# Expert-row gather of the PEER stage: separate transfers for the u and v tables, each with its own completion semaphores

A Trainium2 kernel in raw Bass, reviewed for correctness before it was run.

## The reference

~~~python
import math
import jax
import jax.numpy as jnp
from jax import lax
import numpy as np
D_MODEL = 1024
BATCH = 1
SEQ = 1024
DEPTH = 1
CHUNK = 64
HEAD_DIM = 64
SB_HEADS = 8
SB_WIDTH = SB_HEADS * HEAD_DIM
SW_Q_HEADS = 8
SW_KV_HEADS = 2
SW_GROUP = SW_Q_HEADS // SW_KV_HEADS
SW_WIDTH = SW_Q_HEADS * HEAD_DIM
SW_KV_WIDTH = SW_KV_HEADS * HEAD_DIM
WINDOW = 128
WINDOW_CHUNKS = WINDOW // CHUNK
Q_BLOCK = 128
N_BRANCH = 2
IN_WIDTH = 3 * SB_WIDTH + SW_WIDTH + 2 * SW_KV_WIDTH + N_BRANCH * D_MODEL
IN_SPLITS = (SB_WIDTH, 2 * SB_WIDTH, 3 * SB_WIDTH,
             3 * SB_WIDTH + SW_WIDTH,
             3 * SB_WIDTH + SW_WIDTH + SW_KV_WIDTH,
             3 * SB_WIDTH + SW_WIDTH + 2 * SW_KV_WIDTH,
             3 * SB_WIDTH + SW_WIDTH + 2 * SW_KV_WIDTH + D_MODEL)
PEER_HEADS = 8
PEER_NKEYS = 128
PEER_EXPERTS = PEER_NKEYS * PEER_NKEYS
PEER_QDIM = 256
PEER_HALF = PEER_QDIM // 2
PEER_TOPK = 16
PEER_BLOCK = 128
RMS_EPS = 1e-6
kernel_name = 'hybrid_sb_swa_peer_adaln_block'
def _rmsnorm(x, g):
    xf = x.astype(jnp.float32)
    y = xf * lax.rsqrt(jnp.mean(xf * xf, axis=-1, keepdims=True) + RMS_EPS)
    return (y * g.astype(jnp.float32)).astype(x.dtype)
def _modulate(h, shift, scale):
    return h * (1.0 + scale[:, None, :]) + shift[:, None, :]
def _alibi_slopes(n_heads):
    return 2.0 ** (-8.0 * jnp.arange(1, n_heads + 1, dtype=jnp.float32) / n_heads)
def stick_breaking_attention(q, k, v):
    s_len = q.shape[2]
    scale = HEAD_DIM ** -0.5
    outs = []
    for qs in range(0, s_len, Q_BLOCK):
        ke = qs + Q_BLOCK
        z = jnp.einsum('bhqd,bhkd->bhqk', q[:, :, qs:ke], k[:, :, :ke]).astype(jnp.float32) * scale
        t_pos = qs + jnp.arange(Q_BLOCK, dtype=jnp.int32)[:, None]
        s_pos = jnp.arange(ke, dtype=jnp.int32)[None, :]
        mask = s_pos < t_pos
        log_keep = jnp.where(mask, -jax.nn.softplus(z), 0.0)
        suffix = lax.cumsum(log_keep, axis=3, reverse=True) - log_keep
        attn = jnp.where(mask, jnp.exp(jax.nn.log_sigmoid(z) + suffix), 0.0)
        outs.append(jnp.einsum('bhqk,bhkd->bhqd', attn.astype(v.dtype), v[:, :, :ke]))
    return jnp.concatenate(outs, axis=2)
def sliding_window_sink_attention(q, k, v, sinks):
    b, s_len, _ = q.shape
    n_chunks = s_len // CHUNK
    band = WINDOW_CHUNKS * CHUNK
    pad = WINDOW_CHUNKS - 1
    qc = q.reshape(b, n_chunks, CHUNK, SW_KV_HEADS, SW_GROUP, HEAD_DIM)
    kc = k.reshape(b, n_chunks, CHUNK, SW_KV_HEADS, HEAD_DIM)
    vc = v.reshape(b, n_chunks, CHUNK, SW_KV_HEADS, HEAD_DIM)
    pad_cfg = ((0, 0), (pad, 0), (0, 0), (0, 0), (0, 0))
    kp = jnp.pad(kc, pad_cfg)
    vp = jnp.pad(vc, pad_cfg)
    k_band = jnp.concatenate([kp[:, w:w + n_chunks] for w in range(WINDOW_CHUNKS)], axis=2)
    v_band = jnp.concatenate([vp[:, w:w + n_chunks] for w in range(WINDOW_CHUNKS)], axis=2)
    scores = jnp.einsum('bcqhgd,bckhd->bchgqk', qc, k_band).astype(jnp.float32) * (HEAD_DIM ** -0.5)
    q_off = jnp.arange(CHUNK, dtype=jnp.int32)
    k_off = jnp.arange(band, dtype=jnp.int32) - pad * CHUNK
    dist = jnp.abs(q_off[:, None] - k_off[None, :]).astype(jnp.float32)
    slopes = _alibi_slopes(SW_Q_HEADS).reshape(SW_KV_HEADS, SW_GROUP, 1, 1)
    scores = scores - slopes * dist
    k_abs = jnp.arange(n_chunks, dtype=jnp.int32)[:, None] * CHUNK + k_off[None, :]
    valid = (k_abs >= 0)[None, :, None, None, None, :]
    scores = jnp.where(valid, scores, -jnp.inf)
    sink = jnp.broadcast_to(sinks.astype(jnp.float32).reshape(SW_KV_HEADS, SW_GROUP, 1, 1),
                            scores.shape[:-1] + (1,))
    probs = jax.nn.softmax(jnp.concatenate([scores, sink], axis=-1), axis=-1)[..., :-1]
    out = jnp.einsum('bchgqk,bckhd->bcqhgd', probs.astype(v.dtype), v_band)
    return out.reshape(b, s_len, SW_WIDTH)
def peer_ffn(h, w_q, sub_keys, expert_u, expert_v):
    b, s_len, d = h.shape
    hb = h.reshape((b * s_len) // PEER_BLOCK, PEER_BLOCK, d)
    def block(xb):
        q = (xb @ w_q).reshape(PEER_BLOCK, PEER_HEADS, 2, PEER_HALF)
        sub_s = jnp.einsum('thpc,hpnc->thpn', q, sub_keys).astype(jnp.float32)
        top_s, top_i = lax.top_k(sub_s, PEER_TOPK)
        cand_s = top_s[:, :, 0, :, None] + top_s[:, :, 1, None, :]
        cand_i = top_i[:, :, 0, :, None] * PEER_NKEYS + top_i[:, :, 1, None, :]
        best_s, best_j = lax.top_k(cand_s.reshape(PEER_BLOCK, PEER_HEADS, PEER_TOPK * PEER_TOPK), PEER_TOPK)
        experts = jnp.take_along_axis(cand_i.reshape(PEER_BLOCK, PEER_HEADS, PEER_TOPK * PEER_TOPK),
                                      best_j, axis=-1)
        gate = jax.nn.softmax(best_s, axis=-1)
        act = jax.nn.gelu(jnp.einsum('td,thkd->thk', xb, expert_u[experts]), approximate=False)
        w = (gate * act.astype(jnp.float32)).astype(xb.dtype)
        return jnp.einsum('thk,thkd->td', w, expert_v[experts])
    return lax.map(block, hb).reshape(b, s_len, d)
def setup_inputs(seed: int = 0) -> dict:
    key = jax.random.key(seed)
    ks = jax.random.split(key, 16)
    f32 = jnp.float32
    d = D_MODEL
    return {
        'x': jax.random.normal(ks[0], (BATCH, SEQ, d), f32),
        'c': jax.random.normal(ks[1], (BATCH, d), f32),
        'w_ada': jax.random.normal(ks[2], (DEPTH, d, 6 * d), f32) * d ** -0.5,
        'b_ada': jax.random.normal(ks[3], (DEPTH, 6 * d), f32) * 0.01,
        'norm1_g': 1.0 + 0.02 * jax.random.normal(ks[4], (DEPTH, d), f32),
        'w_in': jax.random.normal(ks[5], (DEPTH, d, IN_WIDTH), f32) * d ** -0.5,
        'sb_proj': jax.random.normal(ks[6], (DEPTH, SB_WIDTH, d), f32) * SB_WIDTH ** -0.5,
        'sw_proj': jax.random.normal(ks[7], (DEPTH, SW_WIDTH, d), f32) * SW_WIDTH ** -0.5,
        'sw_sinks': jax.random.normal(ks[8], (DEPTH, SW_Q_HEADS), f32),
        'w_out': jax.random.normal(ks[9], (DEPTH, d, d), f32) * d ** -0.5,
        'norm2_g': 1.0 + 0.02 * jax.random.normal(ks[10], (DEPTH, d), f32),
        'peer_wq': jax.random.normal(ks[11], (DEPTH, d, PEER_HEADS * PEER_QDIM), f32) * d ** -0.5,
        'peer_sub_keys': jax.random.normal(ks[12], (DEPTH, PEER_HEADS, 2, PEER_NKEYS, PEER_HALF), f32) * PEER_HALF ** -0.5,
        'peer_u': jax.random.normal(ks[13], (DEPTH, PEER_EXPERTS, d), f32) * d ** -0.5,
        'peer_v': jax.random.normal(ks[14], (DEPTH, PEER_EXPERTS, d), f32) * PEER_HEADS ** -0.5,
        'final_g': 1.0 + 0.02 * jax.random.normal(ks[15], (d,), f32),
    }
def reference(x, c, w_ada, b_ada, norm1_g, w_in, sb_proj, sw_proj, sw_sinks, w_out,
              norm2_g, peer_wq, peer_sub_keys, peer_u, peer_v, final_g):
    b, s_len, _ = x.shape
    for l in range(DEPTH):
        mod = jax.nn.silu(c) @ w_ada[l] + b_ada[l]
        shift1, scale1, gate1, shift2, scale2, gate2 = jnp.split(mod, 6, axis=-1)
        h = _modulate(_rmsnorm(x, norm1_g[l]), shift1, scale1)
        proj = h @ w_in[l]
        qa, ka, va, qb, kb, vb, ga, gb = jnp.split(proj, IN_SPLITS, axis=-1)
        heads = lambda t: t.reshape(b, s_len, SB_HEADS, HEAD_DIM).transpose(0, 2, 1, 3)
        y_sb = stick_breaking_attention(heads(qa), heads(ka), heads(va))
        y_sb = y_sb.transpose(0, 2, 1, 3).reshape(b, s_len, SB_WIDTH)
        y_sw = sliding_window_sink_attention(qb, kb, vb, sw_sinks[l])
        merged = jax.nn.sigmoid(ga) * (y_sb @ sb_proj[l]) + jax.nn.sigmoid(gb) * (y_sw @ sw_proj[l])
        x = x + gate1[:, None, :] * (merged @ w_out[l])
        h2 = _modulate(_rmsnorm(x, norm2_g[l]), shift2, scale2)
        x = x + gate2[:, None, :] * peer_ffn(h2, peer_wq[l], peer_sub_keys[l], peer_u[l], peer_v[l])
    return _rmsnorm(x, final_g)
_drawn_inputs = setup_inputs
def setup_inputs(seed=0):
    import zlib
    import numpy as np
    out = dict(_drawn_inputs(seed))
    spreads = {}
    factors = {'b_ada': 3.125,
     'norm1_g': 3.929,
     'sw_sinks': 187.392,
     'norm2_g': 10.487,
     'final_g': 22.541}
    for name, (base, spread) in spreads.items():
        noise = np.random.default_rng([zlib.crc32(name.encode()), seed]).standard_normal(out[name].shape)
        drawn = base * np.exp(spread * noise) if base else spread * noise
        out[name] = jnp.asarray(drawn.astype(out[name].dtype))
    for name, factor in factors.items():
        out[name] = (out[name] * factor).astype(out[name].dtype)
    return out
~~~

## The kernel before

This version passed the check below.

Parts that the change does not touch are left out, as marked.

~~~python
from contextlib import ExitStack
import numpy as np
import concourse.bass as bass
from concourse import mybir
F32 = mybir.dt.float32
U32 = mybir.dt.uint32
BF16 = mybir.dt.bfloat16
ALU = mybir.AluOpType
ACT = mybir.ActivationFunctionType
AX = mybir.AxisListType.X
P = 128
D = 1024
S = 1024
KT = D // P
NB = S // P
HALF = 512
DH = 64
SCALE = DH ** -0.5
SB_PAIRS = 4
SW_HEADS = 8
CHUNK = 64
BAND = 3 * CHUNK
HEADS = 8
NKEYS = 128
TOPK = 16
PICKS = NB * TOPK
RING = 8
EPS = 1e-6
LOWEST = -3.0e38
EXP_LN_TABLES = 6
LED = 1
HT = 0
R4 = 8192
R2 = 16384
R3 = 24576
R1 = 32768
MODS = 40960
ARENA = MODS + 6 * D
SHIFT1, SCALE1, GATE1, SHIFT2, SCALE2, GATE2 = range(6)
class Chain:
    def __init__(self, eng, sem):
        self.eng, self.sem, self.n, self.turn, self.per = eng, sem, 0, None, 0
    def __call__(self, ins):
        ins.then_inc(self.sem, 1)
        self.n += 1
        more = 0 if self.turn is None else self.turn * self.per
        self.eng.wait_ge(self.sem, more + self.n)
    def enter(self, turn, per):
        self.turn, self.per, self.at = turn, per, self.n
    def leave(self, turns):
        assert self.n - self.at == self.per, (self.n - self.at, self.per)
        self.n = self.at + turns * self.per
        self.turn = None
def apart(eng, steps):
    eng.sem_inc(steps, 1)
def lead(eng, *semaphores):
    for s in semaphores:
        eng.sem_inc(s, LED)
def load_exp_ln_tables(nc, act):
    act.add_instruction(mybir.InstLoadActFuncSet(name=nc.get_next_instruction_name(), act_func_set_id=EXP_LN_TABLES,
                                                 engine=mybir.EngineType.Activation, ins=[], outs=[]))
def stick_chunks():
    out = []
    for e in range(2):
        for s in reversed(range(NB)):
            cuts = [(HALF, S), (s * P, HALF)] if s < 4 else [(s * P, S)]
            out += [(e, s, lo, hi) for lo, hi in cuts]
    return out
def build(nc, x, c8, w_ada, b_ada, g1, g2, gf, w_sb, w_sw, sinks, w_mg, w_out, w_q, sk, uv, consts, x1_dram, out):
    with ExitStack() as ctx:
        def sb(name, shape, dt=F32):
            return ctx.enter_context(nc.sbuf_tensor(name, shape, dt))
        def sem(name):
            return ctx.enter_context(nc.semaphore(name))
        arena = sb("arena", [P, ARENA])
        ident = sb("ident", [P, P])
        tri = sb("tri", [P, P])
        negones = sb("negones", [P, P])
        ident_b = sb("ident_b", [P, P], BF16)
        unseen_b = sb("unseen_b", [P, P], BF16)
        iota16 = sb("iota16", [P, TOPK])
        big = sb("big", [P, 2048])
        stats = sb("stats", [P, 32])
        sink_row = sb("sink_row", [P, SW_HEADS])
        small = sb("small", [P, 64])
        pb = ctx.enter_context(nc.psum_tensor("pb", [P, 8, HALF], F32))
        def at(off, n):
            return arena[:, off:off + n]
        def mod(v):
            return at(MODS + v * D, D)
        def rows(off, a, b):
            return at(off, a * b).rearrange("p (a b) -> p a b", a=a)
        hT = rows(HT, KT, S)
        dve_steps = sem("dve_steps")
        pool_steps = sem("pool_steps")
        in_small = sem("in_small")
        in_consts = sem("in_consts")
        in_rows = sem("in_rows")
        in_bias = sem("in_bias")
        in_x = sem("in_x")
        in_ada = [sem(f"in_ada{i}") for i in range(4)]
        in_wsb = sem("in_wsb")
        in_wsw = sem("in_wsw")
        sig_c = sem("sig_c")
        c_wide = sem("c_wide")
        ada_mm = sem("ada_mm")
        ada_act = sem("ada_act")
        ada_dve = sem("ada_dve")
        sq_done = sem("sq_done")
        rinv = sem("rinv")
        rstd_done = sem("rstd_done")
        h_done = sem("h_done")
        tr_done = sem("tr_done")
        tr_act = sem("tr_act")
        tr_dve = sem("tr_dve")
        dve_own = sem("dve_own")
        wada = rows(R4, 4, 4096)
        cb = rows(R1, KT, P)
        brow = arena[0:1, R1 + 1024:R1 + 1024 + 6 * D]
        xt = rows(R3, NB, D)
        chain_at = [0]
        TABLE = SW_HEADS * BAND
        DVE_HALVES = (2, 3, 8, 9)
# ... lines 124 to 126 left out
        with nc.Block() as block:
            @block.sync
            def _(sp):
                sp.dma_start(small[:, 0:KT], c8).then_inc(in_small, 16)
                sp.dma_start(brow, b_ada).then_inc(in_bias, 16)
                for j in range(4):
                    sp.dma_start(wada[:, j, :], w_ada[j].rearrange("p k n -> p (k n)")).then_inc(in_ada[j % 4], 16)
                    if j == 1:
                        sp.dma_start(xt, x.rearrange("(b p) d -> p b d", p=P)).then_inc(in_x, 16)
                sp.dma_start(mod(SCALE1), g1.partition_broadcast(P)).then_inc(in_rows, 16)
                sp.dma_start(mod(SCALE2), g2.partition_broadcast(P)).then_inc(in_rows, 16)
                sp.dma_start(sink_row[:], sinks.partition_broadcast(P)).then_inc(in_rows, 16)
                for j in range(4, 12):
                    sp.wait_ge(ada_mm, j - 3)
                    sp.dma_start(wada[:, j % 4, :], w_ada[j].rearrange("p k n -> p (k n)")).then_inc(in_ada[j % 4], 16)
                sp.wait_ge(ada_mm, 9)
                sp.dma_start(at(R4, 3072), w_sb[0]).then_inc(in_wsb, 16)
                sp.wait_ge(ada_mm, 12)
                sp.dma_start(at(R2, 6144), w_sw).then_inc(in_wsw, 16)
            @block.gpsimd
            def _(pool):
                pool.dma_start(ident[:], consts[:, 0:P]).then_inc(in_consts, 16)
                pool.dma_start(tri[:], consts[:, P:2 * P]).then_inc(in_consts, 16)
                pool.dma_start(iota16[:], consts[:, 2 * P:2 * P + TOPK]).then_inc(in_consts, 16)
                pool.dma_start(big[:, 0:TABLE + P], consts[:, 2 * P + TOPK:2 * P + TOPK + TABLE + P]).then_inc(in_consts, 16)
            @block.scalar
            def _(act):
# ... lines 154 to 245 left out
        NC = len(chunks)
# ... lines 247 to 265 left out
        AHEAD = 4
        DEEP = 6
        ZBANKS = 6
        zabs = rows(R1 + 3072, DEEP, HALF)
        spl = rows(R3 + 4096, DEEP, HALF)
        attn = rows(R4 + 5120, DEEP, HALF)
        def buf(ring, c, n):
            return ring[:, c % DEEP, 0:n]
        ysbT = rows(R3, SB_PAIRS, S)
        yswT = rows(R3 + 4096, SB_PAIRS, S)
        with nc.Block() as block:
            @block.sync
            def _(sp):
                with sp.Fori(0, SB_PAIRS - 1) as t:
                    sp.wait_ge(proj, t * 6 + 6)
                    sp.dma_start(at(R4, 3072), w_sb[bass.ds(t + 1, 1)].rearrange("a p f -> (a p) f")).then_inc(in_wsb, 16)
            @block.scalar
            def _(act):
                lead(act, att_done, y_taken)
                load_exp_ln_tables(nc, act)
                with act.Fori(0, SB_PAIRS) as t:
# ... lines 287 to 306 left out
                    for i in range(2):
                        act.activation(ysbT[:, bass.ds(t, 1), i * HALF:(i + 1) * HALF].rearrange("p a b -> p (a b)"),
                                       pb[:, 6 + i, :], ACT.Copy).then_inc(y_taken, 1)
            @block.vector
            def _(dve):
                lead(dve, proj_dve, sp_done, later_done)
                with dve.Fori(0, SB_PAIRS) as t:
# ... lines 314 to 317 left out
                    def positive(c):
# ... lines 319 to 321 left out
                        dve.wait_ge(later_done, LED + t * NC + max(c - DEEP + 1, 0))
                        dve.tensor_scalar(buf(spl, c, n), pb[:, c % ZBANKS, 0:n], 0.0, None, ALU.max).then_inc(relu_done, 1)
                    def magnitude(c):
                        n = chunks[c][3] - chunks[c][2]
# ... lines 326 to 434 left out
        SCB = 3
# ... lines 436 to 441 left out
        with nc.Block() as block:
            @block.sync
            def _(sp):
                sp.dma_start(at(MODS, 2048), w_q[0]).then_inc(in_wq, 16)
            def part(b):
                off = CHUNK if b == 0 else 0
                return sc2[:, b % SCB, :].rearrange("p (h n) -> p h n", h=SW_HEADS)[:, :, off:], BAND - off
            @block.gpsimd
            def _(pool):
                pool.memset(prob[:, :, 0:CHUNK], 0.0).then_inc(pool_sw, 1)
                def shift(b):
                    s, n = part(b)
                    pool.wait_ge(peaked, b + 1)
                    pool.tensor_tensor(s, s, peak[:, b % SCB, :].unsqueeze(2).to_broadcast([P, SW_HEADS, n]),
                                       ALU.subtract).then_inc(shifted, 1)
                shift(0)
                shift(1)
                for b in range(NB):
                    s, n = part(b)
                    pool.wait_ge(summed, b + 1)
                    if b:
                        pool.wait_ge(pt_done, 2 * b)
                        pool.wait_ge(probs_done, b)
                    else:
                        pool.wait_ge(pool_sw, 1)
                    pool.tensor_tensor(prob[:, :, 256 - n:], s, total[:, b % SCB, :].unsqueeze(2).to_broadcast([P, SW_HEADS, n]),
                                       ALU.mult).then_inc(probs_done, 1)
                    if b + 2 < NB:
# ... lines 470 to 608 left out
        with nc.Block() as block:
            @block.sync
            def _(sp):
                for u in range(2):
                    sp.dma_start(at(R4 + 3072 * u, 3072), w_mg[u]).then_inc(in_wmg2[u], 16)
                sp.dma_start(at(R1, 8192), w_out).then_inc(in_wout, 16)
                with sp.Fori(0, KT // 2 - 1) as t:
                    for u in range(2):
                        sp.wait_ge(branch_mm, t * 8 + 4 * u + 4)
                        sp.dma_start(at(R4 + 3072 * u, 3072), w_mg[bass.ds(t * 2 + 2 + u, 1)].rearrange("a p f -> (a p) f")).then_inc(in_wmg2[u], 16)
            @block.tensor
            def _(pe):
# ... lines 621 to 646 left out
            def _(dve):
                lead(dve, gated, merged_done)
                with dve.Fori(0, KT // 2) as t:
                    for u in range(2):
# ... lines 651 to 655 left out
                        for i in range(2):
                            dve.tensor_tensor(mergedT[:, bass.ds(t * 2 + u, 1), i * HALF:(i + 1) * HALF].rearrange("p a b -> p (a b)"),
                                              sig[:, i, :], sig[:, 2 + i, :], ALU.add).then_inc(merged_done, 1)
        out_mm = sem("out_mm")
# ... lines 660 to 673 left out
        with nc.Block() as block:
            @block.sync
            def _(sp):
                for b in range(NB):
                    sp.dma_start(xt[:, b, :], x[b * P:(b + 1) * P, :]).then_inc(in_x2[b], 16)
                for b in range(NB):
                    sp.wait_ge(x1_done, b + 1)
                    sp.dma_start(x1_dram[b * P:(b + 1) * P, :], xt[:, b, :]).then_inc(x1_stored, 16)
            @block.tensor
            def _(pe):
# ... lines 684 to 692 left out
                            t.then_inc(tr2_done, 1)
                pe.wait_ge(in_wout, 16)
                for b in range(NB):
                    if b >= 2:
                        pe.wait_ge(x1_scaled, b - 1)
                    for i in range(2):
                        for k in range(KT):
                            m = pe.matmul(pb[:, 2 * (b % 2) + i, :], mergedT[:, k, b * P:(b + 1) * P], wout[:, k, i * HALF:(i + 1) * HALF],
                                          start=(k == 0), stop=(k == KT - 1))
                    m.then_inc(out_mm, 1)
                    if b:
                        transposes(b - 1)
                transposes(NB - 1)
            @block.scalar
            def _(act):
                for b in range(NB):
                    act.wait_ge(x1_done, b + 1)
                    act.activation(h2[:, b, :], xt[:, b, :], ACT.Square, accum_out=stats[:, b:b + 1]).then_inc(x1_square, 1)
                    act.wait_ge(rinv2, b + 1)
                    act.activation(stats[:, 16 + b:17 + b], stats[:, 8 + b:9 + b], ACT.Sqrt).then_inc(rstd2, 1)
                    if b:
                        act.wait_ge(tr2_done, 2 * b - 1)
                        act.activation(h2T[:, 0:4, (b - 1) * P:b * P], pb[:, 4 + 2 * ((b - 1) % 2), :].rearrange("p (a b) -> p a b", a=4),
                                       ACT.Copy).then_inc(tr2_act, 1)
                act.wait_ge(tr2_done, 2 * NB - 1)
                act.activation(h2T[:, 0:4, S - P:S], pb[:, 4 + 2 * ((NB - 1) % 2), :].rearrange("p (a b) -> p a b", a=4),
                               ACT.Copy).then_inc(tr2_act, 1)
            @block.vector
            def _(dve):
                link = Chain(dve, dve_o)
                def residual(b):
                    dve.wait_ge(out_mm, b + 1)
                    dve.tensor_tensor(h2[:, b, :], pb[:, 2 * (b % 2):2 * (b % 2) + 2, :].rearrange("p a b -> p (a b)"), mod(GATE1),
                                      ALU.mult).then_inc(x1_scaled, 1)
                    dve.wait_ge(x1_scaled, b + 1)
                    dve.wait_ge(in_x2[b], 16)
                    dve.tensor_tensor(xt[:, b, :], xt[:, b, :], h2[:, b, :], ALU.add).then_inc(x1_done, 1)
                def take(b):
                    dve.wait_ge(tr2_done, 2 * b + 2)
                    dve.tensor_copy(h2T[:, 4:8, b * P:(b + 1) * P],
                                    pb[:, 5 + 2 * (b % 2), :].rearrange("p (a b) -> p a b", a=4)).then_inc(tr2_dve, 1)
                for b in range(NB):
                    residual(b)
                    dve.wait_ge(x1_square, b + 1)
                    link(dve.tensor_scalar(stats[:, 24 + b:25 + b], stats[:, b:b + 1], 1.0 / D, EPS, ALU.mult, ALU.add))
                    dve.reciprocal(stats[:, 8 + b:9 + b], stats[:, 24 + b:25 + b]).then_inc(rinv2, 1)
                    if b:
                        take(b - 1)
                    dve.wait_ge(rstd2, b + 1)
                    link(dve.scalar_tensor_tensor(out=h2[:, b, :], in0=xt[:, b, :], scalar=stats[:, 16 + b:17 + b],
                                                  in1=mod(SCALE2), op0=ALU.mult, op1=ALU.mult))
                    dve.tensor_tensor(h2[:, b, :], h2[:, b, :], mod(SHIFT2), ALU.add).then_inc(h2_done, 1)
                take(NB - 1)
        gathered = [sem(f"gathered{i}") for i in range(RING)]
        ring_free = sem("ring_free")
        acc_free = sem("acc_free")
        zeroed = sem("zeroed")
        in_wqn = sem("in_wqn")
        q_mm = sem("q_mm")
        q_taken = sem("q_taken")
        s_mm = sem("s_mm")
        s_taken = sem("s_taken")
        s_used = sem("s_used")
        picked = sem("picked")
        picked_exp = sem("picked_exp")
        published = sem("published")
        dots_done = sem("dots_done")
        gelu_done = sem("gelu_done")
        diag_done = sem("diag_done")
        idg_done = sem("idg_done")
        dve_p = sem("dve_p")
        ring = rows(R3, RING, 2 * D)
        acc = rows(R2, NB, D)
        wq = at(MODS, 2048).rearrange("p (a k f) -> p a k f", a=2, k=KT)
        qpT = at(MODS + 2 * D, S)
        ssb = rows(MODS + 3 * D, NB, NKEYS)
        tiny = MODS + 4 * D
        vals = [rows(tiny + 128 * i, NB, TOPK) for i in range(2)]
        best = rows(tiny + 256, NB, TOPK)
        fl = [rows(tiny + 384 + 128 * i, NB, TOPK) for i in range(2)]
        res = [rows(tiny + 640 + 128 * i, NB, TOPK) for i in range(2)]
        gate_next = rows(tiny + 896, NB, TOPK)
        kidx = [sb(f"kidx{i}", [P, NB, TOPK], U32) for i in range(2)]
        bidx = sb("bidx", [P, NB, TOPK], U32)
        part_u = sb("part_u", [P, NB, TOPK], U32)
        idx_next = sb("idx_next", [P, PICKS], U32)
        idx_cur = sb("idx_cur", [P, PICKS], U32)
        gate_cur = sb("gate_cur", [P, PICKS])
        sks = sb("sks", [P, 2, NKEYS])
        dots = sb("dots", [P, RING])
        gl = sb("gl", [P, 4])
        idg = sb("idg", [P, 4, P])
        dg = sb("dg", [P, 4, P])
        norm = sb("norm", [P, NB])
        cand = big[:].rearrange("p (b i j) -> p b i j", b=NB, i=TOPK)
        SPLITS = (0, PICKS // 2, 96)
        OWN = NB // 2
        DVE_PER_TURN = 2 * NB * 4 + 1 + NB * 4 + 1 + 12 + 6 + 2
        Q_AT = (0, 20)
        S_AT = (18, 38)
        TOP_AT = (22, 44)
        CAND_AT, BEST_AT, DECODE_AT = 53, 54, 74
        with nc.Block() as block:
            @block.sync
            def _(sp):
                sp.dma_start(sks[:].rearrange("p a n -> p (a n)"), sk[0]).then_inc(in_wqn, 16)
                sp.wait_ge(x1_stored, 16 * NB)
                with sp.Fori(0, HEADS - 1) as t:
                    sp.wait_ge(s_mm, t * 2 + 2)
                    sp.dma_start(at(MODS, 2048), w_q[bass.ds(t + 1, 1)].rearrange("a p f -> (a p) f")).then_inc(in_wq, 16)
                    sp.dma_start(sks[:].rearrange("p a n -> p (a n)"), sk[bass.ds(t + 1, 1)].rearrange("a p f -> (a p) f")).then_inc(in_wqn, 16)
            @block.gpsimd
            def _(pool):
                pool.memset(at(R2, 8192), 0.0).then_inc(zeroed, 1)
                pool.wait_ge(x1_stored, 16 * NB)
                def gathers(t):
                    for n in range(PICKS):
                        if n in SPLITS:
                            pool.wait_ge(published, t * 3 + SPLITS.index(n) + 1)
                        pool.wait_ge(ring_free, t * PICKS + n + 1)
                        apart(pool, pool_steps)
                        pool.indirect_dma_start(ring[:, n % RING, :], None, uv,
                                                bass.IndirectOffsetOnAxis(ap=idx_cur[:, n:n + 1], axis=0)).then_inc(gathered[n % RING], 16)
                with pool.Fori(0, HEADS) as t:
                    gathers(t)
            @block.tensor
            def _(pe):
                def project(h, p, i):
                    half, k = i // KT, i % KT
                    if p == 0 and i == 0:
                        pe.wait_ge(in_wq, h * 16 + 16)
                        pe.wait_ge(in_wqn, h * 16 + 16)
                    if i == 0:
                        pe.wait_ge(q_taken, h * 4 + 2 * p)
                    m = pe.matmul(pb[:, half, :], wq[:, p, k, :], h2T[:, k, half * HALF:(half + 1) * HALF],
                                  start=(k == 0), stop=(k == KT - 1))
                    if k == KT - 1:
                        m.then_inc(q_mm, 1)
                def half_scores(h, p, b):
                    if b == 0:
                        pe.wait_ge(q_taken, h * 4 + 2 * p + 2)
                        pe.wait_ge(s_taken, h * 4 + 2 * p)
                    m = pe.matmul(pb[:, 2 + b // 4, (b % 4) * P:(b % 4 + 1) * P], qpT[:, b * P:(b + 1) * P], sks[:, p, :],
                                  start=True, stop=True)
                    if b == NB - 1:
                        m.then_inc(s_mm, 1)
                def turn(t, keys):
                    for n in range(PICKS):
                        if keys:
                            for p in range(2):
                                if Q_AT[p] <= n < Q_AT[p] + 16:
                                    project(t + 1, p, n - Q_AT[p])
                                if S_AT[p] <= n < S_AT[p] + 2:
                                    for b in range(4 * (n - S_AT[p]), 4 * (n - S_AT[p]) + 4):
                                        half_scores(t + 1, p, b)
                        b, k = n // TOPK, n % TOPK
                        if k == 0:
                            pe.wait_ge(acc_free, t * NB + b + 1)
                        pe.wait_ge(diag_done, LED + t * PICKS + n + 1)
                        for i in range(2):
                            m = pe.matmul(pb[:, 4 + 2 * (b % 2) + i, :], dg[:, n % 4, :],
                                          ring[:, n % RING, D + i * HALF:D + (i + 1) * HALF], start=(k == 0), stop=(k == TOPK - 1))
                        m.then_inc(ring_free, 1)
                pe.sem_inc(ring_free, RING)
                pe.sem_inc(acc_free, 2)
                pe.wait_ge(in_wq, 16)
                pe.wait_ge(in_wqn, 16)
                for i in range(2):
                    for p in range(2):
                        if i:
                            pe.wait_ge(q_taken, p + 1)
                        for k in range(KT):
                            m = pe.matmul(pb[:, p, :], wq[:, p, k, :], h2T[:, k, i * HALF:(i + 1) * HALF],
                                          start=(k == 0), stop=(k == KT - 1))
                        m.then_inc(q_mm, 1)
                    pe.wait_ge(q_taken, 2 * i + 2)
                    if i:
                        pe.wait_ge(s_taken, 2)
                    for p in range(2):
                        for b in range(OWN):
                            m = pe.matmul(pb[:, 2 + p, b * P:(b + 1) * P], qpT[:, p * HALF + b * P:p * HALF + (b + 1) * P],
                                          sks[:, p, :], start=True, stop=True)
                    m.then_inc(s_mm, 1)
                with pe.Fori(0, HEADS - 1) as t:
                    turn(t, True)
                turn(HEADS - 1, False)
            @block.scalar
            def _(act):
                def take_query(h, p, i):
                    act.wait_ge(q_mm, h * 4 + 2 * p + i + 1)
                    act.wait_ge(s_mm, h * 2 + p)
                    act.activation(qpT[:, i * HALF:(i + 1) * HALF], pb[:, i, :], ACT.Copy).then_inc(q_taken, 1)
                def take_scores(h, p):
                    act.wait_ge(s_mm, h * 2 + p + 1)
                    act.wait_ge(s_used, h * 2 + p)
                    for i in range(2):
                        act.activation(ssb[:, 4 * i:4 * i + 4, :].rearrange("p a b -> p (a b)"), pb[:, 2 + i, :], ACT.Copy).then_inc(s_taken, 1)
                def gate_exp(count, blocks=slice(0, NB)):
                    act.wait_ge(picked, count)
                    act.activation(best[:, blocks], best[:, blocks], ACT.Exp).then_inc(picked_exp, 1)
                def scaled_identity(t, n):
                    if n in SPLITS:
                        act.wait_ge(published, t * 3 + SPLITS.index(n) + 1)
                    act.wait_ge(diag_done, LED + t * PICKS + max(n - 3, 0))
                    act.activation(idg[:, n % 4, :], ident[:], ACT.Copy, scale=gate_cur[:, n:n + 1]).then_inc(idg_done, 1)
                def turn(t, keys):
                    for n in (0, 1):
                        scaled_identity(t, n)
                    for n in range(0, PICKS, 2):
                        for m in (n + 2, n + 3):
                            if m < PICKS:
                                scaled_identity(t, m)
                        act.wait_ge(dots_done, t * PICKS + n + 2)
                        act.wait_ge(diag_done, LED + t * PICKS + n)
                        act.activation(gl[:, 0:2], dots[:, n % RING:n % RING + 2], ACT.Gelu).then_inc(gelu_done, 1)
                        act.wait_ge(gelu_done, t * (PICKS // 2) + n // 2 + 1)
                        act.wait_ge(idg_done, t * PICKS + n + 2)
                        for m in (n, n + 1):
                            act.wait_ge(ring_free, t * PICKS + m - 3 + RING)
                            act.activation(dg[:, m % 4, :], idg[:, m % 4, :], ACT.Copy, scale=gl[:, m - n:m - n + 1]).then_inc(diag_done, 1)
                        if keys:
# ... lines 914 to 939 left out
            def _(dve):
                link = Chain(dve, dve_p)
                def top16(values, indices, scores):
                    apart(dve, dve_steps)
                    link(dve.max(values[:, 0:8], scores))
                    apart(dve, dve_steps)
                    link(dve.max_index(indices[:, 0:8], values[:, 0:8], scores))
                    apart(dve, dve_steps)
                    link(dve.match_replace(scores, values[:, 0:8], scores, LOWEST))
                    apart(dve, dve_steps)
                    link(dve.max(values[:, 8:16], scores))
                    apart(dve, dve_steps)
                    return dve.max_index(indices[:, 8:16], values[:, 8:16], scores)
                def top_half(h, p, b):
# ... lines 954 to 967 left out
                def decode(count, step, blocks=slice(0, NB)):
# ... lines 969 to 977 left out
                    if step < 12 and q == 0:
                        if p == 0:
                            link(dve.tensor_scalar(part, bidx[:, blocks], 4, None, ALU.logical_shift_right))
                        else:
                            link(dve.tensor_scalar(part, bidx[:, blocks], TOPK - 1, None, ALU.bitwise_and))
                    elif step < 12 and q == 1:
                        link(dve.tensor_copy(f, part_u[:].rearrange("p b k -> p (b k)")[:, picks]))
# ... lines 985 to 999 left out
                    else:
# ... lines 1001 to 1003 left out
                        link(dve.tensor_tensor(gate_next[:, blocks], top, norm[:, blocks].unsqueeze(2).to_broadcast([P, n, TOPK]), ALU.mult))
                def publish(a, b, parts, before=None):
                    if before is not None:
                        dve.wait_ge(diag_done, LED + before)
                    link(dve.tensor_copy(idx_cur[:, a:b], idx_next[:, a:b]))
                    dve.tensor_copy(gate_cur[:, a:b], gate_next.rearrange("p b k -> p (b k)")[:, a:b]).then_inc(published, parts)
                def add_block(t, b, last):
                    dve.wait_ge(ring_free, t * PICKS + b * TOPK + TOPK + RING)
                    dve.wait_ge(acc_free, t * NB + b + 2)
                    dve.tensor_tensor(acc[:, b, :], acc[:, b, :], pb[:, 4 + 2 * (b % 2):6 + 2 * (b % 2), :].rearrange("p a b -> p (a b)"),
# ... lines 1014 to 1017 left out
                def turn(t, keys):
                    for n in range(PICKS):
                        b = n // TOPK
                        dve.wait_ge(gathered[n % RING], t * (PICKS // RING * 16) + 16 * (n // RING) + 16)
                        u = ring[:, n % RING, 0:D]
                        dve.tensor_tensor_reduce(u, h2[:, b, :], u, 1.0, 0.0, ALU.mult, ALU.add,
                                                 dots[:, n % RING:n % RING + 1]).then_inc(dots_done, 1)
                        if b and n % TOPK == 4:
                            add_block(t, b - 1, not keys)
                        if keys:
# ... lines 1028 to 1034 left out
                            if DECODE_AT <= n < DECODE_AT + 13:
                                decode(None, n - DECODE_AT)
                            if n == DECODE_AT + 22:
                                decode(t + 3, 13)
                            if n == PICKS - 12:
                                publish(0, SPLITS[2], 2, t * PICKS + SPLITS[2])
                    if keys:
                        publish(SPLITS[2], PICKS, 1, t * PICKS + PICKS)
                    add_block(t, NB - 1, not keys)
                dve.wait_ge(zeroed, 1)
                for i in range(2):
# ... lines 1046 to 1058 left out
                    else:
                        publish(SPLITS[1], PICKS, 2)
                with dve.Fori(0, HEADS - 1) as t:
                    before = link.n
# ... lines 1063 to 1078 left out
        with nc.Block() as block:
            @block.sync
            def _(sp):
                sp.dma_start(final_g, gf.partition_broadcast(P)).then_inc(in_gf, 16)
                for b in range(NB):
                    sp.dma_start(xf[:, b, :], x1_dram[b * P:(b + 1) * P, :]).then_inc(in_x1[b], 16)
                for b in range(NB):
                    sp.wait_ge(f_done, b + 1)
# ... lines 1087 to 1100 left out
                    dve.wait_ge(in_x1[b], 16)
                    dve.tensor_tensor(acc[:, b, :], acc[:, b, :], xf[:, b, :], ALU.add).then_inc(f_sum, 1)
                dve.wait_ge(in_gf, 16)
                residual(0)
                for b in range(NB):
                    if b + 1 < NB:
                        residual(b + 1)
                    dve.wait_ge(f_square, b + 1)
                    link(dve.tensor_scalar(stats[:, 24 + b:25 + b], stats[:, b:b + 1], 1.0 / D, EPS, ALU.mult, ALU.add))
                    dve.reciprocal(stats[:, 8 + b:9 + b], stats[:, 24 + b:25 + b]).then_inc(f_rinv, 1)
                    dve.wait_ge(f_rstd, b + 1)
                    dve.scalar_tensor_tensor(out=acc[:, b, :], in0=acc[:, b, :], scalar=stats[:, 16 + b:17 + b],
                                             in1=final_g, op0=ALU.mult, op1=ALU.mult).then_inc(f_done, 1)
def shape_constants():
    j, s = np.mgrid[0:P, 0:P]
    tri = -(j >= s).astype(np.float32)
    t, k = np.mgrid[0:P, 0:BAND]
    key = k - CHUNK
    behind = t // CHUNK - key // CHUNK
    seen = (behind == 0) | (behind == 1)
    slopes = 2.0 ** (-8.0 * np.arange(1, SW_HEADS + 1) / SW_HEADS)
    table = np.where(seen[:, None, :], -slopes[None, :, None] * np.abs(t - key)[:, None, :], -1e30)
    iota = np.broadcast_to(np.arange(TOPK, dtype=np.float32), (P, TOPK))
    unseen = np.where(j >= s, -1e30, 0.0)
    return np.concatenate([np.eye(P), tri, iota, table.reshape(P, -1), unseen], axis=1).astype(np.float32)
def kernel(**inputs):
    import concourse.bacc as _bacc
    from concourse.bass_utils import run_bass_kernel_spmd as _run
    a = {k: np.asarray(v) for k, v in inputs.items()}
    w_in = a["w_in"][0]
    sbw = SB_PAIRS * P
    w_sb = w_in[:, :3 * sbw].reshape(KT, P, 3, SB_PAIRS, P).transpose(3, 1, 2, 0, 4).reshape(SB_PAIRS, P, -1)
    o = 3 * sbw
    wq = w_in[:, o:o + 512].reshape(KT, P, 2, 4, DH).transpose(1, 3, 0, 2, 4).reshape(P, 4, KT, P)
    wkv = w_in[:, o + 512:o + 768].reshape(KT, P, 2, P).transpose(1, 2, 0, 3)
    w_sw = np.concatenate([wq, wkv], axis=1).reshape(P, -1)
    gates = w_in[:, o + 768:].reshape(KT, P, 2, KT, P).transpose(3, 1, 2, 0, 4).reshape(KT, P, 2 * KT, P)
    p_sb = a["sb_proj"][0].reshape(4, P, KT, P).transpose(2, 1, 0, 3)
    p_sw = a["sw_proj"][0].reshape(2, 4, DH, D).transpose(1, 0, 2, 3).reshape(4, P, KT, P).transpose(2, 1, 0, 3)
    arrays = {
        "x": a["x"][0],
        "c8": a["c"].reshape(KT, P).T,
        "w_ada": a["w_ada"][0].reshape(KT, P, 12, HALF).transpose(2, 1, 0, 3),
        "b_ada": a["b_ada"],
        "g1": a["norm1_g"][0],
        "g2": a["norm2_g"][0],
        "gf": a["final_g"],
        "w_sb": w_sb,
        "w_sw": w_sw,
        "sinks": a["sw_sinks"][0],
        "w_mg": np.concatenate([gates, p_sb, p_sw], axis=2).reshape(KT, P, -1),
        "w_out": a["w_out"][0].reshape(KT, P, D).transpose(1, 0, 2).reshape(P, -1),
        "w_q": a["peer_wq"][0].reshape(KT, P, HEADS, 2, P).transpose(2, 1, 3, 0, 4).reshape(HEADS, P, -1),
        "sk": a["peer_sub_keys"][0].transpose(0, 3, 1, 2).reshape(HEADS, P, -1),
        "uv": np.concatenate([a["peer_u"][0], a["peer_v"][0]], axis=1),
        "consts": shape_constants(),
    }
    arrays = {k: np.ascontiguousarray(v) for k, v in arrays.items()}
    nc = _bacc.Bacc("TRN2", target_bir_lowering=False, num_devices=1)
    args = [nc.dram_tensor("in_" + k, v.shape, mybir.dt.from_np(v.dtype), kind="ExternalInput").ap() for k, v in arrays.items()]
    args.append(nc.dram_tensor("x1_scratch", (S, D), F32, kind="Internal").ap())
    args.append(nc.dram_tensor("out_0", (S, D), F32, kind="ExternalOutput").ap())
    build(nc, *args)
    r = _run(nc, [{"in_" + k: v for k, v in arrays.items()}], core_ids=[0])
    return r.results[0]["out_0"].reshape(1, S, D)
~~~

## The change

The concatenated `uv` table is replaced by two DRAM inputs, `pu` and `pv`, and each pick issues two indirect gathers, one into each half of its ring slot. The vector engine then needs only the u half before it can form the dot product, so it can start while the v half is still arriving. The tensor engine waits for the v half through the new `gathered_v` semaphores before its matmul. Ring size, index tables and gate handling stay as they were.

~~~diff
--- before.py
+++ after.py
@@ -65,9 +65,9 @@
         for s in reversed(range(NB)):
             cuts = [(HALF, S), (s * P, HALF)] if s < 4 else [(s * P, S)]
             out += [(e, s, lo, hi) for lo, hi in cuts]
     return out
-def build(nc, x, c8, w_ada, b_ada, g1, g2, gf, w_sb, w_sw, sinks, w_mg, w_out, w_q, sk, uv, consts, x1_dram, out):
+def build(nc, x, c8, w_ada, b_ada, g1, g2, gf, w_sb, w_sw, sinks, w_mg, w_out, w_q, sk, pu, pv, consts, x1_dram, out):
     with ExitStack() as ctx:
         def sb(name, shape, dt=F32):
             return ctx.enter_context(nc.sbuf_tensor(name, shape, dt))
         def sem(name):
@@ -743,8 +743,9 @@
                                                   in1=mod(SCALE2), op0=ALU.mult, op1=ALU.mult))
                     dve.tensor_tensor(h2[:, b, :], h2[:, b, :], mod(SHIFT2), ALU.add).then_inc(h2_done, 1)
                 take(NB - 1)
         gathered = [sem(f"gathered{i}") for i in range(RING)]
+        gathered_v = [sem(f"gathered_v{i}") for i in range(RING)]
         ring_free = sem("ring_free")
         acc_free = sem("acc_free")
         zeroed = sem("zeroed")
         in_wqn = sem("in_wqn")
@@ -810,10 +811,13 @@
                         if n in SPLITS:
                             pool.wait_ge(published, t * 3 + SPLITS.index(n) + 1)
                         pool.wait_ge(ring_free, t * PICKS + n + 1)
                         apart(pool, pool_steps)
-                        pool.indirect_dma_start(ring[:, n % RING, :], None, uv,
+                        pool.indirect_dma_start(ring[:, n % RING, 0:D], None, pu,
                                                 bass.IndirectOffsetOnAxis(ap=idx_cur[:, n:n + 1], axis=0)).then_inc(gathered[n % RING], 16)
+                        apart(pool, pool_steps)
+                        pool.indirect_dma_start(ring[:, n % RING, D:2 * D], None, pv,
+                                                bass.IndirectOffsetOnAxis(ap=idx_cur[:, n:n + 1], axis=0)).then_inc(gathered_v[n % RING], 16)
                 with pool.Fori(0, HEADS) as t:
                     gathers(t)
             @block.tensor
             def _(pe):
@@ -848,8 +852,9 @@
                         b, k = n // TOPK, n % TOPK
                         if k == 0:
                             pe.wait_ge(acc_free, t * NB + b + 1)
                         pe.wait_ge(diag_done, LED + t * PICKS + n + 1)
+                        pe.wait_ge(gathered_v[n % RING], t * (PICKS // RING * 16) + 16 * (n // RING) + 16)
                         for i in range(2):
                             m = pe.matmul(pb[:, 4 + 2 * (b % 2) + i, :], dg[:, n % 4, :],
                                           ring[:, n % RING, D + i * HALF:D + (i + 1) * HALF], start=(k == 0), stop=(k == TOPK - 1))
                         m.then_inc(ring_free, 1)
@@ -1151,9 +1156,10 @@
         "w_mg": np.concatenate([gates, p_sb, p_sw], axis=2).reshape(KT, P, -1),
         "w_out": a["w_out"][0].reshape(KT, P, D).transpose(1, 0, 2).reshape(P, -1),
         "w_q": a["peer_wq"][0].reshape(KT, P, HEADS, 2, P).transpose(2, 1, 3, 0, 4).reshape(HEADS, P, -1),
         "sk": a["peer_sub_keys"][0].transpose(0, 3, 1, 2).reshape(HEADS, P, -1),
-        "uv": np.concatenate([a["peer_u"][0], a["peer_v"][0]], axis=1),
+        "pu": a["peer_u"][0],
+        "pv": a["peer_v"][0],
         "consts": shape_constants(),
     }
     arrays = {k: np.ascontiguousarray(v) for k, v in arrays.items()}
     nc = _bacc.Bacc("TRN2", target_bir_lowering=False, num_devices=1)
~~~

## The check

The check is the build for the chip, then a run in the instruction-level simulator with its race detector on. The run must end, and the outputs must be finite and agree with the reference within bounds. The ways it can end:

A. it passes
B. a data race: two accesses to the same memory (SBUF, PSUM or DRAM) that nothing orders, a PSUM bank conflict among them
C. a semaphore race: a wait that different increments can meet, or an increment or clear that is not ordered with a wait and can change what the wait sees
D. deadlock or hang: instructions wait on each other for ever, whether the build finds the cycle, the simulator stops, or the run times out
E. NaN or inf turns up in an output or on the way
F. wrong values: finite, but they differ from the reference by more than the check allows
G. a read of memory that was never written or still holds another tile's data, or an access out of bounds
H. the build refuses the kernel: no space, an operand or instruction that the hardware rules do not allow, or a check of the builder such as low-precision accumulation
I. the chip stops the program with an error

## The review, before the run

**Ring slots, v half.** The v gather of pick n is issued after `pool.wait_ge(ring_free, t * PICKS + n + 1)`. With the initial credit of 8, that means matmul n-8 is complete, and that matmul was the slot's last reader. The new PE wait on `gathered_v` orders the write before the read. Safe.

**Ring slots, u half.** DVE reads and overwrites u in place. Matmul n-8 waits on `diag_done`, which follows gelu and `dots_done` of n-8, so the next u gather is ordered after DVE's access. The two halves are disjoint byte ranges. Safe.

**Counts on `gathered_v`.** Each slot gets 16 gathers per turn, so 256 per turn, and the wait is `t * 256 + 16 * (n // RING) + 16`. The maximum is 2048. The next gather on the same semaphore needs matmul n, which has already passed this wait, so only one DMA per semaphore is in flight. The last turn uses t = 7 as a plain integer. Safe.

**Deadlock.** Pool issues v(n) straight after u(n) under the same credit. PE's new wait depends only on that issue. No cycle.

**Shapes and build.** The source rows are 1024 floats and each destination slice is D wide. Eight more semaphores should fit, though omitted lines prevent an exact count. `pool_steps` is only incremented in the code shown.

**Index buffer `idx_cur`.** Pool's gathers read it, and DVE's `publish` overwrites it for the next head. `publish` waits only on `dve.wait_ge(diag_done, LED + before)`. Before the change, DVE had waited on `gathered` for every pick, and that one DMA was the only reader of its index column. Its completion therefore covered the index read. Now each column has a second reader, the v gather, whose completion goes only to PE.

First publish, `publish(0, SPLITS[2], 2, ...)` at n = 116:
- DVE has seen u(116).
- Pool issued u(116) after `ring_free` ≥ t*128 + 117, so matmul 108 is done and v(0..108) have landed.
- Columns 0..95 are free to overwrite. Safe, by transitivity.

Second publish, `publish(SPLITS[2], PICKS, 1, t * PICKS + PICKS)`, writes columns 96..127:
- u(127) proves `ring_free` ≥ t*128 + 128, so matmuls through 119 are done.
- The last diag adds more through `act.wait_ge(ring_free, t * PICKS + m - 3 + RING)` at m = 127. That is t*128 + 132, so 124 matmuls are done and v(0..123) have landed.
- Nothing covers completion of v(127).
- If Pool reads indices synchronously in program order, v(124..126) are covered by u(127). v(127) still is not: it is issued after u(127), and no semaphore leads from it to DVE before the copy.
- The wait that would cover it is in `add_block(t, NB - 1, not keys)`: `ring_free` ≥ t*128 + 136, all 128 matmuls. That call comes after `publish`.

So `link(dve.tensor_copy(idx_cur[:, a:b], idx_next[:, a:b]))` is an unordered write against the v gather's read of `idx_cur[:, 127:128]`. The Trainium skill's DMA: Bandwidth & Descriptors page says the completion semaphore is the ordering an author has between DMAs. Being on the same queue as u(127) therefore does not stand in for v(127)'s own completion. This can occur in every turn of DVE's `Fori(0, HEADS - 1)`.

**Values.** In practice v(127) should be issued soon after u(127). The publish comes only after u(127) lands and the reduce, gelu and diag have run. The stale-index outcome is therefore unlikely to appear in the numbers, and a race detector is the likelier way to catch it.

`gate_cur` is still protected: ACT's reads precede `diag_done`.

**Least trusted place:** the end-of-turn publish of columns 96..127. The remaining doubt is whether the detector treats the index operand of an indirect DMA as a tracked read.

A 0.15, B 0.75, C 0.03, D 0.02, E 0.005, F 0.015, G 0.01, H 0.015, I 0.005

Forecast: B.

## The result

The version failed with a data race.

~~~text
RaceCondition: Single-core race (core 0)
WRITE(idx_cur) without proper synchronization with prior op READ(idx_cur) that updates gathered_v7 to 256, but this WRITE only waited on gathered_v7 >= 240.
Prior Instruction I-4560 :  PL DMACopy out=[dt.float32@arena_set+39936:[[47104, 128], [1, 1024]]] in=[dt.float32@in_pv_set:[[1024, 16384], [1, 1024]], dt.uint32@idx_cur_set+127:[[128, 128], [1, 1]], R[Pool_last_index_4558]] queue=qPoolDynamic mode=Copy oob_is_err=True cce_op=AluOpType.bypass single_packet=False ant_dge_precooked=False  update:S[gathered_v7]+=16
Current Instruction I-9612 : DVE TensorCopy wait:S[diag_done]>=R[DVE_tmp_9609] out=[dt.uint32@idx_cur_set+96:[[128, 128], [1, 32]]] in=[dt.uint32@idx_next_set+96:[[128, 128], [1, 32]]]  update:S[dve_p]++1
~~~

## The repair

A later version passed the same check. Against the failing version:

~~~diff
--- before.py
+++ after.py
@@ -1003,19 +1003,19 @@
                         link(dve.tensor_copy(norm[:, blocks], best[:, blocks, 0]))
                         dve.tensor_tensor(top, top, norm[:, blocks].unsqueeze(2).to_broadcast([P, n, TOPK]), ALU.subtract).then_inc(picked, 1)
                     else:
                         dve.wait_ge(picked_exp, count)
                         link(dve.tensor_reduce(norm[:, blocks], top, AX, ALU.add))
                         link(dve.reciprocal(norm[:, blocks], norm[:, blocks]))
                         link(dve.tensor_tensor(gate_next[:, blocks], top, norm[:, blocks].unsqueeze(2).to_broadcast([P, n, TOPK]), ALU.mult))
                 def publish(a, b, parts, before=None):
                     if before is not None:
-                        dve.wait_ge(diag_done, LED + before)
+                        dve.wait_ge(ring_free, RING + before)
                     link(dve.tensor_copy(idx_cur[:, a:b], idx_next[:, a:b]))
                     dve.tensor_copy(gate_cur[:, a:b], gate_next.rearrange("p b k -> p (b k)")[:, a:b]).then_inc(published, parts)
                 def add_block(t, b, last):
                     dve.wait_ge(ring_free, t * PICKS + b * TOPK + TOPK + RING)
                     dve.wait_ge(acc_free, t * NB + b + 2)
                     dve.tensor_tensor(acc[:, b, :], acc[:, b, :], pb[:, 4 + 2 * (b % 2):6 + 2 * (b % 2), :].rearrange("p a b -> p (a b)"),
                                       ALU.add).then_inc(acc_free, 1)
                     if last:
                         dve.wait_ge(acc_free, t * NB + b + 3)
~~~

## Why

**The fault.** The change gives every column of `idx_cur` a second reader, the gather from `pv`. That gather signals only `gathered_v[n % RING]`, and in the code shown only the tensor engine waits on this semaphore. The line that overwrites the columns is unchanged: `publish` waits on `dve.wait_ge(diag_done, LED + before)` and then runs `link(dve.tensor_copy(idx_cur[:, a:b], idx_next[:, a:b]))`.

**Why the old version was ordered.** One gather read column n. The vector engine waits on `gathered[n % RING]` for every pick before its dot product, so by the publish of columns 96 to 127 it had seen every index reader complete. After the split, that wait does not cover the `pv` gather of the same pick.

**The tool's numbers.**
- Slot 7 serves picks 7, 15, …, 127, which is sixteen gathers per turn at 16 each. Pick 127 raises `gathered_v7` to 256 in the first trip (t = 0), and the prior instruction reads `idx_cur_set+127`.
- The vector engine knows that u(127) has landed. Pool issued u(127) after `pool.wait_ge(ring_free, t * PICKS + n + 1)`, here 128. With the initial credit of 8, that is 120 completed matmuls, 0 to 119.
- Matmul 119 had waited for `gathered_v7` at 16 * 14 + 16 = 240. This is the message's "only waited on gathered_v7 >= 240".
- The `diag_done` path adds a little. The diagonal of pick 127 waits for `ring_free` ≥ 127 - 3 + 8 = 132, so matmuls up to 123 are done. Pick 123 uses slot 3, so slot 7 stays at 240.
- Diagonal 127 comes before matmul 127, and it is matmul 127 that waits for v(127). So `diag_done` at its full count says nothing of v(127).

The write is the copy at `idx_cur_set+96` of 32 columns, which is the end-of-turn `publish(SPLITS[2], PICKS, 1, t * PICKS + PICKS)`.

**The repair.** Its one changed line replaces the wait with `dve.wait_ge(ring_free, RING + before)`.
- For the end-of-turn call, `before` is t*128 + 128, so the wait asks for t*128 + 136. That is the credit of 8 plus every matmul of the turn. Matmul 127 has waited for `gathered_v7` at t*256 + 256, so the chain runs from the gather to the tensor engine to `ring_free` to the copy. This is a real cure: an ordering that was missing now exists.
- For the publish at pick 116, the new wait asks for t*128 + 104. The issue of u(116) already required t*128 + 117, so nothing is added there.
- The dropped `diag_done` wait also protected `gate_cur`. That protection remains: matmul n waits for `diag_done` of n, and the scalar engine raises that only after waiting on `idg_done`, which follows its reads of `gate_cur`.
- The new wait cannot close a cycle. Matmul 127's accumulator bank is released by an earlier `add_block` of the same turn. The `add_block(t, NB - 1, not keys)` that follows `publish` already waited for the same t*128 + 136.

**What is not settled.** The message names column 127 only. Whether the checker also held v(124) to v(126) unordered, or took u(127) on the same queue to cover them, is not shown. By their own semaphores alone, nothing orders them either. Later trips repeat the pattern, but no report of them is shown.

## On a chip

It could, but probably seldom: if the copy lands before v(127)'s index is read, that gather fetches the row of the next head's index, and the output is finite but wrong with no error. The DMA: Bandwidth & Descriptors page of the Trainium skill makes the full completion increment the sign that a DMA is done, and in the code no such sign from v(127) reaches the vector engine before the copy. That v(127) is issued straight after u(127), and so most likely before the dot product, gelu and diagonal end, speaks for a narrow window; nothing was run on a chip.

## The review in hindsight

The review was right in letter, place and instruction. The deciding step was to treat `idx_cur` as a buffer whose set of readers had grown, and then to ask which completions the vector engine could prove at each `publish`. Its count that u(127) proves matmuls through 119 is the tool's 240, and its "no semaphore leads from it to DVE before the copy" is the tool's missing wait. It also pointed at the `ring_free` value of t*128 + 136, waited for just after `publish`, and the repair waits for that same threshold ahead of the copy as well.

It cited the skill's rule about order between two DMAs to deny that u(127) stands in for v(127), which is sound. The conflict itself is between a DMA's index read and a vector-engine write, and that part rests on the semaphore chain. Its stated doubt, whether the index operand is a tracked read, is answered by the message, which lists `READ(idx_cur)`.

## What to carry to other kernels

When one transfer is split in two, list everything the old transfer read as well as what it wrote, index operands included. A buffer that both parts still read, as `idx_cur` here, now has a second reader with its own completion, and every later overwrite needs an order behind both. For each overwrite, count the last value of each new semaphore that the writer can prove, through other engines if need be, and compare it with the last reader's. A signal that follows neither a wait on the second half's completion, direct or through another engine, nor anything else that implies it, as `diag_done` of pick 127 here, proves nothing about that half.
